# A change to a kernel

A Trainium2 kernel in raw Bass. Each change is traced through the code before it is run; then its result is given, and at the end why.

## The inputs

From the reference program:

~~~python
D_MODEL = 1024
BATCH = 1
SEQ = 512
DEPTH = 2
HEAD_DIM = 64
MLA_HEADS = 8
MLA_NOPE = 64
MLA_ROPE = 32
MLA_V = 64
MLA_Q_LORA = 384
MLA_KV_LORA = 256
ROPE_THETA = 10000.0
SWA_HEADS = 8
SWA_KV_HEADS = 2
SWA_WINDOW = 128
REL_BUCKETS = 32
REL_MAX_DIST = 128
FOX_HEADS = 16
D_FF = 4 * D_MODEL
D_PLE = 256
BLOCK_Q = 128
DN_ALPHA = (2 * DEPTH) ** 0.25
DN_BETA = (8 * DEPTH) ** -0.25
NORM_EPS = 1e-5
NEG_INF = -1e30
N_EVEN = (DEPTH + 1) // 2
N_ODD = DEPTH // 2
EVEN_SPLIT = (MLA_Q_LORA, MLA_KV_LORA, MLA_ROPE, SWA_HEADS * HEAD_DIM,
              SWA_KV_HEADS * HEAD_DIM, SWA_KV_HEADS * HEAD_DIM)
EVEN_IN = MLA_Q_LORA + MLA_KV_LORA + MLA_ROPE + (SWA_HEADS + 2 * SWA_KV_HEADS) * HEAD_DIM
EVEN_MIX = MLA_HEADS * MLA_V + SWA_HEADS * HEAD_DIM
ODD_SPLIT = (FOX_HEADS * HEAD_DIM, FOX_HEADS * HEAD_DIM, FOX_HEADS * HEAD_DIM, FOX_HEADS)
ODD_IN = 3 * FOX_HEADS * HEAD_DIM + FOX_HEADS
ODD_MIX = FOX_HEADS * HEAD_DIM
DEPTH_2 = 1
CHUNK = 64
HEAD_SIZE = 64
def setup_inputs(seed=0):
    out = dict(first_inputs(seed))
    for name, value in second_inputs(seed + 1).items():
        if name != "x":
            out[name + "_2"] = value
    return out
def setup_inputs(seed=0):
    import zlib
    import numpy as np
    out = dict(_drawn_inputs(seed))
    spreads = {}
    factors = {'rel_bias': 2.815,
     'ev_q_norm': 8.0,
     'ev_kv_norm': 8.0,
     'ev_sinks': 60.774,
     'ple_b_gate': 8.0,
     'b_gate_2': 3.838,
     'aaa_a0_2': 4.518,
     'k_k_2': 41.613,
     'k_a_2': 4.059,
     'ln_x_g_2': 4.556,
     'ln_x_b_2': 8.0,
     'conv_b_2': 5.172,
     'conv_ln_g_2': 3.585,
     'conv_ln_b_2': 8.0,
     'norm_ff_g_2': 3.524}
    for name, (base, spread) in spreads.items():
        noise = np.random.default_rng([zlib.crc32(name.encode()), seed]).standard_normal(out[name].shape)
        drawn = base * np.exp(spread * noise) if base else spread * noise
        out[name] = __import__('jax').numpy.asarray(drawn.astype(out[name].dtype))
    for name, factor in factors.items():
        out[name] = (out[name] * factor).astype(out[name].dtype)
    return out
~~~

## The kernel

This version passes the check below. Parts that the changes do not touch are left out, as marked.

~~~python
from contextlib import ExitStack
import numpy as np
import concourse.bass as bass
from concourse import mybir
F32 = mybir.dt.float32
F32R = mybir.dt.float32r
ALU = mybir.AluOpType
ACT = mybir.ActivationFunctionType
AX = mybir.AxisListType.X
P = 128
T = 512
D = 1024
NC = D // P
NB = T // P
# ... lines 15 to 18 left out
MLA_SCALE = 96 ** -0.5
HEAD_SCALE = 64 ** -0.5
class Idx:
    def __init__(self, turn, k):
        self.turn, self.k = turn, k
    def __add__(self, n):
        return Idx(self.turn, self.k + n)
    @property
    def v(self):
        return self.turn * 4 + self.k
    def over4(self):
        return self.turn + self.k // 4
    def over2(self):
        return self.turn * 2 + self.k // 2
# ... lines 33 to 47 left out
        self.rms = 0
# ... lines 49 to 74 left out
class Chain:
    def __init__(self, eng, sem):
        self.eng, self.sem, self.n, self.turn, self.per = eng, sem, 0, 0, 0
    def link(self, ins):
        self.n += 1
        ins.then_inc(self.sem, 1)
        self.eng.wait_ge(self.sem, self.turn * self.per + self.n)
    def lagged(self, ins):
        self.n += 1
        ins.then_inc(self.sem, 1)
        self.eng.wait_ge(self.sem, self.turn * self.per + self.n - 1)
# ... lines 86 to 99 left out
def build(nc, A, n_panels, b2_start):
    ctx = ExitStack()
    with ctx:
        def sb(name, shape, dt=F32, at=ctx):
            return at.enter_context(nc.sbuf_tensor("sb_" + name, shape, dt))
        def sem(name):
            return ctx.enter_context(nc.semaphore(name))
# ... lines 107 to 113 left out
        ident = sb("ident", [P, P])
        ones = sb("ones", [P, P])
# ... lines 116 to 119 left out
        sq = sb("sq", [P, 2, T])
        eps = sb("eps", [P, 16])
        w4 = sb("w4", [P, 4 * T])
        s1, s1c, sd, rs = (w4[:, i * T:(i + 1) * T] for i in range(4))
# ... lines 124 to 126 left out
        tok_var, tok_sd, tok_inv = by_tok[:, 32:40], by_tok[:, 40:48], by_tok[:, 48:56]
        psum = ctx.enter_context(nc.psum_tensor("banks", [P, 8, T], F32))
        def pcol(name, c=0):
            o = PAR[name][0]
            if isinstance(c, Idx):
                c = c.v
            return par[:, o + c:o + c + 1] if isinstance(c, int) else par[:, bass.ds(c + o, 1)]
# ... lines 134 to 140 left out
        with ExitStack() as part:
            qa = sb("qa", [P, 4, T], F32, part)
            ka = sb("ka", [P, 4, T], F32, part)
            va = sb("va", [P, NB, T], F32, part)
            vs = sb("vs", [P, NB, P], F32, part)
# ... lines 146 to 150 left out
            with ExitStack() as swa:
# ... lines 152 to 156 left out
                bias = [a[:, :, :].rearrange("p a (b n) -> p (a b) n", b=2) for a in (t2, sq)]
# ... lines 158 to 188 left out
        cu, em, rn, kkn = s1, s1c, sd, rs
        tap_slots = [s1, s1c, sd, rs, t2[:, 1, :], s1c, sd]
        y_squares = [sq[:, 0, :], sq[:, 1, :], t2[:, 0, :], t2[:, 1, :]]
# ... lines 192 to 206 left out
        decay_rows = nc.dram_tensor("decay_rows", [16, T], F32, kind="Internal")
        panel_in = [sem(f"panel_in{i}") for i in range(SLOTS)]
        hi_ready, lo_ready = sem("hi_ready"), sem("lo_ready")
        panel_done, mid_done = sem("panel_done"), sem("mid_done")
        bank_free = [sem("bank0_free"), sem("bank1_free")]
# ... lines 212 to 217 stand in the diff
        s1_ready, mu_done, d_ready, sq_ready, sq_used = (sem(n) for n in (
            "s1_ready", "mu_done", "d_ready", "sq_ready", "sq_used"))
        sd_ready, t_ready, nhi_ready = sem("sd_ready"), sem("t_ready"), sem("nhi_ready")
        pp_in, ph_ready, pl_ready, xn_ready, xnh_ready = (sem(n) for n in (
            "pp_in", "ph_ready", "pl_ready", "xn_ready", "xnh_ready"))
        s_ready, nm_ready, exp_done, rc_done, p_ready, pt_ready, pt_copied, v_done, ohi_done = (sem(n) for n in (
            "s_ready", "nm_ready", "exp_done", "rc_done", "p_ready", "pt_ready", "pt_copied", "v_done", "ohi_done"))
        lat_sq, lat_ss, lat_sd, lat_t, lat_h, lat_l = (sem(n) for n in (
            "lat_sq", "lat_ss", "lat_sd", "lat_t", "lat_h", "lat_l"))
        snk_ready, brow_ps, brow_out, bias_in, fox_a, fox_b, rows_out, decay_in, const_set = (sem(n) for n in (
            "snk_ready", "brow_ps", "brow_out", "bias_in", "fox_a", "fox_b", "rows_out", "decay_in", "const_set"))
        brow_mm, fox_bias_in, mask_set, bias_set = sem("brow_mm"), sem("fox_bias_in"), sem("mask_set"), sem("bias_set")
        scaled, wk_in, wk_set, lora_h, lora_l, m_done, mrg_h, cw_in, yz, ysg = (sem(n) for n in (
            "scaled", "wk_in", "wk_set", "lora_h", "lora_l", "m_done", "mrg_h", "cw_in", "yz", "ysg"))
        lora_z, lora_t = sem("lora_z"), sem("lora_t")
        tap_ready, tap_used = sem("tap_ready"), sem("tap_used")
        qa_copied, qa_rotated = sem("qa_copied"), sem("qa_rotated")
        p_second = sem("p_second")
        y_total, y_low = sem("y_total"), sem("y_low")
        pair_pe, pair_act, pair_dve = sem("pair_pe"), sem("pair_act"), sem("pair_dve")
        post_pe, post_act, post_dve = sem("post_pe"), sem("post_act"), sem("post_dve")
        half_pe, half_act, half_dve, half_pool = sem("half_pe"), sem("half_act"), sem("half_dve"), sem("half_pool")
        stored, h_low, inverse_in, inverse_out = sem("stored"), sem("h_low"), sem("inverse_in"), sem("inverse_out")
        rms_hi, rms_sq, rms_sq_used, rms_ss, rms_sd, h2_ready, fin_ready = (sem(n) for n in (
            "rms_hi", "rms_sq", "rms_sq_used", "rms_ss", "rms_sd", "h2_ready", "fin_ready"))
        ln_part, ln_shift, ln_d, ln_sq, ln_sq_used, ln_sums, ln_early, ln_late, ln_mean, ln_var, ln_inv, ln_sub = (sem(n) for n in (
            "ln_part", "ln_shift", "ln_d", "ln_sq", "ln_sq_used", "ln_sums", "ln_early", "ln_late", "ln_mean", "ln_var", "ln_inv",
            "ln_sub"))
        ln_mean_spread, ln_inv_spread, ln_hi, ln_low_even = (sem(n) for n in (
# ... lines 247 to 256 left out
        def tile_of(kind, units, j):
            u, q = divmod(j, NB)
            return u, NB - 1 - q if kind != "swa" and u == units - 1 else q
        def second(kind, t):
            return t - (4 * NB if kind == "fox" else 0)
# ... lines 262 to 271 left out
        def _(sp):
            for s in range(SLOTS):
                sp.dma_start(raw[:, s, :], A["w"][s]).then_inc(panel_in[s], 16)
                sp.dma_start(x[:, 2 * s:2 * s + 2, :], A["xT"][:, 2 * s:2 * s + 2, :]).then_inc(x_in[s], 16)
                if s == 0:
                    sp.dma_start(par[:, :], A["par"]).then_inc(par_in, 16)
                    sp.dma_start(ident[:, :], A["ident"]).then_inc(par_in, 16)
                    sp.dma_start(mask[:, :], A["mask"]).then_inc(par_in, 16)
            def load(q):
                s = q.k % SLOTS
# ... lines 282 to 291 stand in the diff
        M_W, M_MM, M_P, M_TA, M_TW, M_X, M_Z = M_A, M_DG, M_R, M_BD, M_KD, M_B, M_K
        def both(first, second):
            return slice(first, second + 1, second - first)
        def quad(g, first, second):
            return m_all[:, both(first, second), 4 * g:4 * g + 4, :].rearrange("p s c n -> p c s n")
        def one(g, m):
# ... lines 298 to 320 left out
        def bank(product):
            if product.split(".")[0] in WIDE:
# ... lines 323 to 328 left out
        def each(m):
            return m.unsqueeze(1).broadcast_to([P, 4, 64])
# ... lines 331 to 355 left out
        def _(act):
            w = Walk()
            def split(q, cols=D):
                if isinstance(q.turn, int):
                    if q.v >= n_pan:
                        return
                    if q.v in (B2 + 1, B2 + 3):
                        act.wait_ge(scaled, 1 if q.v == B2 + 1 else 2)
                s = q.k % SLOTS
                act.wait_ge(panel_in[s], q.over4() * 16 + 16)
                if q.k >= SLOTS:
                    act.wait_ge(panel_done, (q + -3).v)
                nc.scalar.copy(wh[:, s, 0:cols], raw[:, s, 0:cols]).then_inc(hi_ready, 1)
            def panels(n, body):
                p0, g0 = w.p, w.g
                def step(j):
                    split(j + (p0 + 3))
# ... lines 373 to 376 left out
            def up():
                u0 = w.u
                def body(j, p, b):
                    act.wait_ge(panel_done, (p + 1).v)
                    act.wait_ge(u_free, (j + (u0 + 1)).v)
                    nc.scalar.activation(sq[:, j.k % 2, :], psum[:, b, :], ACT.Relu).then_inc(bank_free[b], 1)
# ... lines 383 to 386 left out
            def stream_squares(beside=lambda: None):
                n0 = NC * w.ln
                def square(c):
# ... lines 390 to 392 left out
                    nc.scalar.activation(sq[:, c % 2, :], x[:, c, :], ACT.Square).then_inc(ln_sq, 1)
                for j in range(NC):
                    split(Idx(0, w.p + 3))
# ... lines 396 to 402 left out
            def stream_norm(square, bcol, q):
                split(Idx(0, w.p + 3))
                square(NC - 1)
                nc.scalar.activation(by_tok[:, 56:57], eps[:, 0:1], ACT.Sqrt)
                act.wait_ge(ln_var, w.ln + 1)
                nc.scalar.activation(tok_sd, tok_var, ACT.Sqrt, bias=eps[:, 0:1]).then_inc(sd_ready, 1)
                def ring(c):
                    return psum[:, 4 + c % 4, :]
                def high(c):
                    act.wait_ge(t_ready, NC * w.norm + c + 1)
                    ins = nc.scalar.activation(bh[0][:, c, :], ring(c), ACT.Identity, bias=pcol(*bcol(c)))
                    if c % 2 == 0:
                        ins.then_inc(ln_hi, 1)
                def whole(c):
                    if c % 2 == 0:
                        act.wait_ge(ln_low_even, NC // 2 * w.ln + c // 2 + 1)
                    nc.scalar.activation(x[:, c, :], ring(c), ACT.Identity, bias=pcol(*bcol(c))).then_inc(nhi_ready, 1)
# ... lines 420 to 437 left out
            def rms_square(c, slot):
                if c >= 2:
                    act.wait_ge(rms_sq_used, (NC - 1) * w.rms + c - 1)
                nc.scalar.activation(sq[:, slot, :], x[:, c, :], ACT.Square).then_inc(rms_sq, 1)
            def rms_root():
# ... lines 443 to 448 stand in the diff
                    act.wait_ge(bank_free[w.g % 2], w.g // 2 + 1)
                    if gain:
                        nc.scalar.activation(bh[0][:, j, :], x[:, j, :], ACT.Identity, scale=pcol(gain, j)).then_inc(rms_hi, 1)
                    rms_square(j, j % 2)
                    w.p += 1
                    w.g += 1
                rms_root()
            def up_scaled():
                h0, d0 = w.h2, NC * 14 + w.h2
                def body(j, p, b):
                    act.wait_ge(bank_free[b], (j + w.g).over2() + 1)
                    act.wait_ge(opnd_dve, (j + (d0 - 1)).v)
                    h = sq[:, j.k % 2, :]
# ... lines 462 to 465 left out
            def ple_high(layer):
                act.wait_ge(pp_in, 16 * (layer + 1))
                nc.scalar.copy(ph[:, :, :], praw).then_inc(ph_ready, 1)
            def projected(q, i):
# ... lines 470 to 474 left out
                nc.scalar.copy(pj[:, 4 * q + i, :], psum[:, b, :]).then_inc(bank_free[b], 1)
            def ple(layer):
                x0 = NC * w.ple
                act.wait_ge(nhi_ready, NC * w.norm)
                def body(j, p, b):
                    act.wait_ge(panel_done, (p + 1).v)
                    nc.scalar.activation(psum[:, 6, :], psum[:, b, :], ACT.Sigmoid,
                                         bias=pcol("ple_b", j + NC * layer)).then_inc(bank_free[b], 1)
                    act.wait_ge(xn_ready, (j + (x0 + 1)).v)
                    nc.scalar.copy(bh[1][:, j.v, :], x[:, j.v, :]).then_inc(xnh_ready, 1)
                if layer == 0:
                    panels(NC, body)
                else:
                    for j in range(NC):
                        split(Idx(0, w.p + 3))
                        b = w.g % 2
                        act.wait_ge(panel_done, w.p + 1)
                        nc.scalar.activation(psum[:, 6, :], psum[:, b, :], ACT.Sigmoid,
                                             bias=pcol("ple_b", j + NC * layer)).then_inc(bank_free[b], 1)
                        act.wait_ge(xn_ready, j + x0 + 1)
                        if j:
                            act.wait_ge(rms_sq_used, j)
                        nc.scalar.activation(sq[:, 1, :], x[:, j, :], ACT.Square).then_inc(rms_sq, 1)
                        nc.scalar.activation(bh[1][:, j, :], x[:, j, :], ACT.Identity,
                                             scale=pcol("norm_mix", j)).then_inc(xnh_ready, 1)
# ... lines 500 to 502 left out
            def attention(kind, units, chunk0):
                t0, g0 = w.t, w.g
                def exps(j):
# ... lines 506 to 510 left out
                    for e in range(2):
                        act.wait_ge(nm_ready, 2 * t + e + 1)
                        nc.scalar.activation(pa[:, ring, e, 0:width], psum[:, score_bank(kind, t, e), 0:width], ACT.Exp,
                                             scale=1.0 if kind == "mla" else -1.0, bias=nm[:, ring, e:e + 1],
                                             accum_out=sm[:, ring, e:e + 1]).then_inc(exp_done, 1)
                    if kind == "swa":
                        for e in range(2):
                            k = u + 4 * e
                            last = nc.scalar.activation(se[:, ring, e:e + 1], nm[:, ring, e:e + 1], ACT.Exp, bias=sink[:, k:k + 1])
                        last.then_inc(snk_ready, 1)
                def high(j):
                    if j % NB == NB - 1:
                        u = j // NB
                        act.wait_ge(v_done, t0 + j + 1)
                        nc.scalar.copy(bh[0][:, chunk0 + u, :], psum[:, (g0 + u) % 2, :]).then_inc(ohi_done, 1)
                def scaled_second(j):
# ... lines 527 to 533 left out
                    nc.scalar.activation(p_e, p_e, ACT.Copy, scale=rc[:, ring, 1:2]).then_inc(p_second, 1)
# ... lines 535 to 537 left out
            def layer0_in():
# ... lines 539 to 542 left out
                for q, c in ((0, 0), (1, 1), (2, None), (3, 2), (4, 3), (5, 4)):
                    split(Idx(0, w.p + 3))
                    if c is not None:
                        b = w.g % 2
                        act.wait_ge(panel_done, w.p + 1)
                        nc.scalar.copy(lat[:, c, :], psum[:, b, :]).then_inc(bank_free[b], 1)
                        square(c, w.g)
                    if q == 3:
                        act.wait_ge(brow_ps, 1)
                        act.dma_start(scratch.ap(), brow[:, :].unsqueeze(1).broadcast_to([8, P, SWA_F])).then_inc(brow_out, 16)
                    w.p += 1
                    w.g += 1
                def queries_and_key(q):
                    b = w.g % 2
                    act.wait_ge(panel_done, w.p + 1)
                    if q == 0:
                        nc.scalar.copy(kw[:, :], psum[:, b, :]).then_inc(bank_free[b], 1)
                    else:
                        nc.scalar.activation(qw[:, q - 1, :], psum[:, b, :], ACT.Copy, scale=HEAD_SCALE).then_inc(bank_free[b], 1)
                    w.p += 1
                    w.g += 1
                def high(c):
                    act.wait_ge(lat_t, c + 1)
                    nc.scalar.copy(lath[:, c, :], lat[:, c, :]).then_inc(lat_h, 1)
# ... lines 567 to 570 left out
                nc.scalar.activation(sd, psum[:, 2, :], ACT.Sqrt, bias=eps_col["rms1"], scale=4.0).then_inc(lat_sd, 1)
                nc.scalar.activation(s1c, psum[:, 3, :], ACT.Sqrt, bias=eps_col["rms1"], scale=1024 / 384).then_inc(lat_sd, 1)
# ... lines 573 to 588 left out
            def mla_in(grp):
# ... lines 590 to 593 left out
                for t in range(4):
# ... lines 595 to 598 left out
                    nc.scalar.activation(qa[0:64, t, :], psum[0:64, (w.g + 2 + t) % 2, :], ACT.Copy,
                                         scale=MLA_SCALE).then_inc(qa_copied, 1)
# ... lines 601 to 617 left out
            def token_major(dst, b, p):
                act.wait_ge(panel_done, p)
                nc.scalar.copy(dst, psum[:, b, :].rearrange("p (a n) -> p a n", a=NB)).then_inc(bank_free[b], 1)
            split(Idx(0, 0))
            for c in range(NC):
                act.wait_ge(x_in[c // 2], 16)
                nc.scalar.copy(bh[1][:, c, :], x[:, c, :]).then_inc(xh0, 1)
            split(Idx(0, 1))
            split(Idx(0, 2))
            act.dma_start(relb[:, :], A["relb"]).then_inc(bias_in, 16)
            act.dma_start(oneh[:, :], A["oneh"]).then_inc(bias_in, 16)
            act.dma_start(negm[:, :], A["negm"]).then_inc(bias_in, 16)
            act.dma_start(sink[:, :], A["sink"].partition_broadcast(P)).then_inc(bias_in, 16)
            act.dma_start(rope[:, :], A["rope"]).then_inc(par_in, 16)
            act.wait_ge(par_in, 64)
            nc.scalar.copy(ident_r[:, :], ident[:, :])
            nc.scalar.copy(mask_r[:, :], mask[:, :]).then_inc(mask_set, 1)
# ... lines 635 to 661 left out
            nc.scalar.activation(ft[:, 0, :], psum[:, b, :], ACT.Identity, bias=fox_bias[:, 0:1]).then_inc(bank_free[b], 1)
# ... lines 663 to 667 left out
            nc.scalar.activation(ft[:, 2, :], ft[:, 1, :], ACT.Exp, scale=-1.0).then_inc(act_step, 1)
            act.wait_ge(act_step, 2)
            nc.scalar.activation(ft[:, 1, :], ft[:, 2, :], ACT.Ln, bias=1.0).then_inc(fox_a, 1)
            act.wait_ge(fox_b, 1)
            act.dma_start(decay_rows.ap(), fc[0:16, :]).then_inc(rows_out, 16)
            for grp in range(GROUPS):
                p0, g0 = w.p, w.g
                def queries(j, p, b):
                    act.wait_ge(panel_done, (p + 1).v)
                    nc.scalar.activation(qa[:, j.v, :], psum[:, b, :], ACT.Copy, scale=HEAD_SCALE).then_inc(bank_free[b], 1)
# ... lines 678 to 699 left out
            act.dma_start(wm[:, :, :], A["wm"]).then_inc(wk_in, 16)
            act.dma_start(o64[:, :], A["o64"]).then_inc(wk_in, 16)
            split(Idx(0, B2 + 3))
            rms_root()
            def h_high(c):
                act.wait_ge(t_ready, NC * w.norm + c + 1)
                nc.scalar.copy(bh[0][:, c, :], psum[:, 5 + 2 * (c % 2), :]).then_inc(nhi_ready, 1)
            act.wait_ge(inverse_in, 1)
            nc.scalar.copy(psum[:, 4, :], rs).then_inc(inverse_out, 1)
# ... lines 709 to 714 left out
            nc.scalar.copy(psum[64:128, 6, :], la[64:128, :]).then_inc(lora_t, 1)
            act.wait_ge(lora_t, 1)
            nc.scalar.copy(lh[0][:, :], psum[:, 6, :]).then_inc(lora_h, 1)
# ... lines 718 to 727 left out
            def decay_tanh(c):
                act.wait_ge(mid_done, m0 + max(2 * c, 1))
                b = tile_bank(c, 0)
                nc.scalar.activation(lw, psum[:, b, :], ACT.Tanh, bias=half_b[:, c:c + 1], scale=0.5).then_inc(bank_free[b], 1)
            def rate_tanh(c):
# ... lines 733 to 737 left out
                nc.scalar.activation(la, psum[:, b, :], ACT.Tanh, bias=half_b[:, 8 + c:9 + c], scale=0.5).then_inc(bank_free[b], 1)
# ... lines 739 to 813 left out
            nc.scalar.activation(rn, kkn, ACT.Tanh, scale=0.5).then_inc(lora_t, 1)
            decays(0)
            act.wait_ge(lora_z, 3)
            nc.scalar.copy(lh[1][:, :], kkn).then_inc(lora_h, 1)
# ... lines 818 to 824 left out
            act.dma_start(cw[:, :, :], A["cw"]).then_inc(cw_in, 16)
            g0 = w.g
            def late_taps(c, some):
                for i in some:
# ... lines 829 to 831 left out
                    nc.scalar.activation(tap_slots[i], ub[:, tap:tap + T], ACT.Identity,
                                         scale=cw[:, c, tap:tap + 1]).then_inc(tap_ready, 1)
            def sigmoid(j, p, b):
# ... lines 835 to 838 left out
                if j.k % 2 == 0:
                    act.wait_ge(panel_done, (p + 1).v)
                    act.wait_ge(bank_free[1 - b], (j + (g0 - 3)).over2() + 1)
                    nc.scalar.activation(sq[:, j.k // 2, :], psum[:, b, :], ACT.Sigmoid,
                                         bias=pcol("b_gate", j.over4()) if j.k else 0.0).then_inc(bank_free[b], 1)
# ... lines 844 to 851 left out
            def root_and_copy():
                nc.scalar.activation(snap, eps[:, 0:1], ACT.Sqrt)
                act.wait_ge(y_total, 1)
                nc.scalar.activation(sd, psum[:, 3, :], ACT.Sqrt, bias=eps_col[True]).then_inc(sd_ready, 1)
                act.wait_ge(inverse_in, 2)
                nc.scalar.copy(psum[:, 4, :], rs).then_inc(inverse_out, 1)
            def gate_of(c):
# ... lines 859 to 861 left out
                nc.scalar.activation(psum[:, 5 + 2 * (c % 2), :], y[:, c, :], ACT.Sigmoid, bias=pcol("cln_b", c)).then_inc(ysg, 1)
            def high_of(c):
                act.wait_ge(yz, c + 1)
                nc.scalar.copy(bh[1][:, c, :], psum[:, 5 + 2 * (c % 2), :]).then_inc(nhi_ready, 1)
            for j in range(NC):
                split(Idx(0, w.p + 3))
# ... lines 868 to 871 left out
                nc.scalar.activation(sg[:, j, :], psum[:, b, :], ACT.Sigmoid, bias=pcol("b_gate", NC + j)).then_inc(bank_free[b], 1)
# ... lines 873 to 883 left out
            def merged(j, p, b):
                act.wait_ge(m_done, (j + 1).v)
                nc.scalar.copy(mh[:, j.v, :], mg[:, j.v, :]).then_inc(mrg_h, 1)
            panels(NC, merged)
            residual_squares("norm_ff")
            for part_name in MLP:
# ... lines 890 to 896 stand in the diff
        def _(dve):
            w = Walk()
            chain = Chain(dve, dve_step)
            link = chain.link
            def panels(n, body, links=0):
# ... lines 902 to 908 left out
            def residual(scale):
                def body(j, p, b, g):
                    dve.wait_ge(panel_done, (p + 1).v)
                    nc.vector.scalar_tensor_tensor(x[:, j.v, :], x[:, j.v, :], scale, psum[:, b, :],
                                                   ALU.mult, ALU.add).then_inc(bank_free[b], 1)
                panels(NC, body)
            def residual_streamed(scale, beside=lambda: None):
# ... lines 916 to 926 left out
                def sum_squares(c):
                    dve.wait_ge(ln_sq, n0 + c + 1)
                    a = sq[:, 0, :] if c == 1 else s1c
                    nc.vector.tensor_tensor(s1c, a, sq[:, c % 2, :], ALU.add).then_inc(ln_sq_used, 2 if c == 1 else 1)
                    dve.wait_ge(ln_sq_used, q0 + c + 1)
                for j in range(NC):
# ... lines 933 to 935 left out
                    nc.vector.scalar_tensor_tensor(x[:, j, :], x[:, j, :], scale, psum[:, b, :],
# ... lines 937 to 957 left out
            def up(hb):
                u0, d0 = w.u, w.od
                def body(j, p, b, g):
                    dve.wait_ge(bank_free[b], g.over2() + 1)
                    h = sq[:, j.k % 2, :]
# ... lines 963 to 970 left out
            def norm_streamed(gcol, bcol):
# ... lines 972 to 974 left out
                def scaled_x(c):
# ... lines 976 to 978 left out
                    nc.vector.scalar_tensor_tensor(psum[:, 4 + c % 4, :], x[:, c, :], pcol(*gcol(c)), psum[:, 3, :],
                                                   ALU.mult, ALU.mult).then_inc(t_ready, 1)
                def low(c):
                    dve.wait_ge(ln_hi, NC // 2 * w.ln + c // 2 + 1)
                    nc.vector.scalar_tensor_tensor(bl[0][:, c, :], psum[:, 4 + c % 4, :], pcol(*bcol(c)),
# ... lines 984 to 992 left out
                nc.vector.reciprocal(tok_inv, tok_sd).then_inc(ln_inv, 1)
# ... lines 994 to 1010 left out
            def rms_sum(c, slot):
                if c == NC - 1:
                    return
                dve.wait_ge(rms_sq, NC * w.rms + c + 1)
                new = sq[:, slot, :]
# ... lines 1016 to 1018 left out
                else:
                    ins = nc.vector.tensor_tensor(s1c if c == NC - 2 else so_far, so_far, new, ALU.add)
                ins.then_inc(rms_sq_used, 1)
                dve.wait_ge(rms_sq_used, (NC - 1) * w.rms + c + 1)
            def rms_inverse():
                dve.wait_ge(rms_sd, w.rms + 1)
                link(nc.vector.reciprocal(rs, sd))
                w.rms += 1
            def residual_squares(gain=None):
                for j in range(NC):
                    g = w.g + j
                    b = g % 2
                    dve.wait_ge(panel_done, w.p + j + 1)
                    nc.vector.scalar_tensor_tensor(x[:, j, :], x[:, j, :], 1.0, psum[:, b, :],
                                                   ALU.mult, ALU.add).then_inc(bank_free[b], 1)
                    if gain:
                        dve.wait_ge(rms_hi, j + 1)
                        nc.vector.scalar_tensor_tensor(bl[0][:, j, :], x[:, j, :], pcol(gain, j), bh[0][:, j, :].bitcast(F32),
                                                       ALU.mult, ALU.subtract).then_inc(opnd_dve, 1)
                    rms_sum(j, j % 2)
# ... lines 1039 to 1045 stand in the diff
                    dve.wait_ge(h2_ready, (j + (h0 + 1)).v)
                    dve.wait_ge(panel_done, (p + 1).v)
                    nc.vector.scalar_tensor_tensor(sq[:, j.k % 2, :], psum[:, b, :], 0.0, rs,
                                                   ALU.max, ALU.mult).then_inc(bank_free[b], 1)
                    dve.wait_ge(h2_ready, (j + (h0 + 3)).v)
                    nc.vector.tensor_tensor(bl[hb][:, j.v, :], t2[:, j.k % 2, :], bh[hb][:, j.v, :].bitcast(F32),
# ... lines 1052 to 1058 left out
            def ple(layer):
# ... lines 1060 to 1069 left out
                else:
                    for j in range(NC):
# ... lines 1072 to 1077 left out
                        nc.vector.scalar_tensor_tensor(bl[1][:, j, :], x[:, j, :], pcol("norm_mix", j), bh[1][:, j, :].bitcast(F32),
# ... lines 1079 to 1088 left out
            def scale_lora(q, gains):
# ... lines 1090 to 1092 left out
                if gains[0] == gains[1]:
                    w_s = raw[:, s, :].rearrange("p (k n) -> p k n", k=NC)
                    first = mu + gains[0] * NC
                    factor = par[:, first:first + NC].unsqueeze(2).broadcast_to([P, NC, P])
                else:
                    w_s = raw[:, s, :].rearrange("p (k e n) -> p k e n", k=NC, e=2)
                    factor = par[:, mu:mu + 2 * NC].rearrange("p (e k) -> p k e", e=2).unsqueeze(3).broadcast_to([P, NC, 2, 64])
                nc.vector.tensor_tensor(w_s, w_s, factor, ALU.mult).then_inc(scaled, 1)
            def attention(kind, units, chunk0):
                t0, g0 = w.t, w.g
                def maxima(j):
# ... lines 1104 to 1111 left out
                    for e in range(2):
                        dve.wait_ge(s_ready, 2 * t + e + 1)
                        s_i = psum[:, score_bank(kind, t, e), 0:width]
                        if kind == "swa":
                            last = nc.vector.tensor_tensor_reduce(s_i, s_i, bias[e][:, u, 2 * P - width:2 * P], -1.0, -NEG,
# ... lines 1117 to 1127 left out
                def inverses(j):
# ... lines 1129 to 1134 left out
                    nc.vector.reciprocal(rc[:, ring, :], sm[:, ring, :]).then_inc(rc_done, 1)
# ... lines 1136 to 1150 left out
                def low(j):
                    if j % NB == NB - 1:
                        u = j // NB
                        b = (g0 + u) % 2
                        dve.wait_ge(ohi_done, t0 // NB + u + 1)
# ... lines 1156 to 1207 left out
            nc.vector.memset(eps[:, 1:2], RMS_EPS).then_inc(const_set, 1)
            nc.vector.memset(sq[:, 0, 0:1], 0.0).then_inc(u_free, 2)
            nc.vector.memset(sq[:, 1, 0:1], 0.0).then_inc(h2_ready, 2)
# ... lines 1211 to 1283 left out
            dve.wait_ge(rms_sd, w.rms + 1)
            nc.vector.reciprocal(rs, sd).then_inc(inverse_in, 1)
# ... lines 1286 to 1297 left out
            def lora_out(i, dst):
                dve.wait_ge(panel_done, w.p + i + 1)
                b = (w.g + i) % 2
                nc.vector.tensor_tensor(dst, psum[:, b, :], rs, ALU.mult).then_inc(bank_free[b], 1)
# ... lines 1302 to 1398 left out
            def half(n):
# ... lines 1400 to 1431 left out
                V.scalar_tensor_tensor(sq[:, 1, :], psum[:, b, :], 64.0, zv, ALU.mult, ALU.mult).then_inc(bank_free[b], 1)
# ... lines 1433 to 1478 left out
            def branches(c):
                def gated(i, dst, slot):
# ... lines 1481 to 1483 left out
                    V.tensor_tensor(dst, psum[:, b, :], sq[:, slot, :], ALU.mult).then_inc(bank_free[b], 1)
# ... lines 1485 to 1515 left out
            V.tensor_copy(s1c, psum[:, 6, :]).then_inc(s1_ready, 1)
# ... lines 1517 to 1519 left out
            def add_square(c):
# ... lines 1521 to 1526 left out
                else:
                    V.tensor_tensor(s1c if c == NC - 1 else so_far, so_far, new, ALU.add).then_inc(sq_used, 1)
# ... lines 1529 to 1535 left out
            V.reciprocal(rs, sd).then_inc(inverse_in, 1)
            dve.wait_ge(inverse_in, 2)
            def scaled_y(c):
                V.scalar_tensor_tensor(y[:, c, :], y[:, c, :], pcol("cln_g", c), rs if c < 2 else psum[:, 4, :],
                                       ALU.mult, ALU.mult).then_inc(t_ready, 1)
            def gated_y(c):
                b = psum[:, 5 + 2 * (c % 2), :]
                dve.wait_ge(ysg, c + 1)
                V.scalar_tensor_tensor(b, y[:, c, :], pcol("cln_b", c), b, ALU.add, ALU.mult).then_inc(yz, 1)
# ... lines 1545 to 1568 left out
            w.od += NC
            residual_squares("norm_ff")
            for part_name in MLP:
                if part_name[0] == "U":
                    up_scaled(1 + int(part_name[1]) % 2)
                elif part_name == "D3":
# ... lines 1575 to 1582 stand in the diff
            w = Walk()
            def low(q, cols=D):
                if isinstance(q.turn, int) and q.v >= n_pan:
                    return
                s = q.k % SLOTS
                pool.wait_ge(hi_ready, (q + 1).v)
# ... lines 1589 to 1602 left out
            def ple_in(layer):
                pool.wait_ge(v_done, w.t)
                pool.dma_start(praw, A["pT"][:, 2 * layer:2 * layer + 2, :]).then_inc(pp_in, 16)
            def attention(kind, units):
                for j in range(NB * units):
# ... lines 1608 to 1612 left out
                    for e in range(heads):
                        p_e = pa[:, ring, e, 0:width]
                        nc.gpsimd.tensor_tensor(p_e, p_e, rc[:, ring, e:e + 1].broadcast_to([P, width]),
                                                ALU.mult).then_inc(p_ready, 2 // heads)
                w.t += NB * units
# ... lines 1618 to 1645 left out
            pool.dma_start(fox_bias[:, :], A["bf"]).then_inc(fox_bias_in, 16)
# ... lines 1647 to 1662 left out
            def half(n):
                started(pool, n, half_pe, half_act)
                last_decay = ep[:, :, 64:65].broadcast_to([P, 8, 64])
# ... lines 1666 to 1670 left out
                st.did(half_pool, "dg", nc.gpsimd.tensor_tensor(
                    m_all[:, M_DG, :, :], eye[:, :].unsqueeze(1).broadcast_to([P, 8, 64]), last_decay, ALU.mult))
# ... lines 1673 to 1700 left out
                    if i > 1:
                        pool.wait_ge(tap_used, c * 6 + (i - 1))
                    nc.gpsimd.tensor_tensor(s1, s1, tap_slots[i], ALU.add).then_inc(tap_used, 1)
            turns(pool, 4 * NC, late_taps)
            w.p += 4 * NC
            panels(NC)
# ... lines 1707 to 1712 stand in the diff
            def three(out, hi_a, lo_a, hi_b, lo_b, first, last):
                nc.tensor.matmul(out, hi_a, hi_b, start=first, stop=False)
                nc.tensor.matmul(out, hi_a, lo_b, start=False, stop=False)
                return nc.tensor.matmul(out, lo_a, hi_b, start=False, stop=last)
            def bank_wait(b, g):
# ... lines 1718 to 1762 left out
            def token_major(bo):
# ... lines 1764 to 1767 left out
                for tb in range(NB):
                    r = slice(tb * P, tb * P + P)
# ... lines 1770 to 1776 left out
            def token_major_wide(bo):
                for half_k in range(2):
                    s = w.p % SLOTS
                    pe.wait_ge(lo_ready, w.p + 1)
                    for tb in range(NB):
                        g = w.g + tb // 2
# ... lines 1783 to 1808 left out
            def norm_mean():
                pe.wait_ge(s1_ready, w.mean + 1)
                w.mean += 1
                nc.tensor.matmul(psum[:, 2, :], ones[:, :], s1c, start=True, stop=True).then_inc(mu_done, 1)
            def rms_total():
                pe.wait_ge(rms_sq_used, (NC - 1) * (w.rms + 1))
                nc.tensor.matmul(psum[:, 3, :], ones[:, :], s1c, start=True, stop=False)
                pe.wait_ge(rms_sq, NC * (w.rms + 1))
                nc.tensor.matmul(psum[:, 3, :], ones[:, :], sq[:, 1, :], start=False, stop=True).then_inc(rms_ss, 1)
                w.rms += 1
# ... lines 1819 to 1831 left out
            def panels_and_sums(bo, late=0):
# ... lines 1833 to 1843 left out
                tokens(3, 8, s1c).then_inc(ln_early, 1)
# ... lines 1845 to 1847 left out
                tokens(6, 8, sq[:, (NC - 1) % 2, :]).then_inc(ln_late, 1)
# ... lines 1849 to 1859 left out
            def filled_norm(layer):
# ... lines 1861 to 1863 left out
                for t in range(4):
# ... lines 1865 to 1874 left out
                    if t == 0:
                        pe.wait_ge(ln_inv, w.ln)
                        along_tokens(3, tok_inv).then_inc(ln_inv_spread, 1)
# ... lines 1878 to 2107 left out
            def half(n):
# ... lines 2109 to 2113 left out
                def product(name, *outs, needs=(), gs=range(2)):
                    for g in gs:
# ... lines 2116 to 2120 left out
                        for j in range(4):
                            for e in range(2):
                                r = slice(64 * e, 64 * e + 64)
                                for o, terms in enumerate(outs):
                                    for t, (a, b) in enumerate(terms):
# ... lines 2126 to 2137 left out
                                        last = nc.tensor.matmul(out, lhs, rhs, start=(t == 0), stop=(t == len(terms) - 1),
                                                                skip_group_check=True)
# ... lines 2140 to 2172 left out
                def grown(ch):
                    for r in head_parts():
                        for i, (a, b) in enumerate(((M_BT, M_TW), (M_KT, M_VT))):
                            last = nc.tensor.matmul(bank(f"c{ch}")[r, 0, :], m_all[r, a, ch, :], m_all[r, b, ch, :], start=(i == 0),
                                                    stop=(ch == 0 and i == 1), skip_group_check=True)
                    return last
                def carried(ch):
                    for r in head_parts():
                        last = nc.tensor.matmul(bank(f"c{ch}")[r, 0, :], m_all[r, M_MM, ch, :], m_s[r, ch, :], start=False, stop=True,
                                                skip_group_check=True)
                    st.did(half_pe, f"c{ch}", last)
                def output(ch):
                    for r in head_parts():
# ... lines 2186 to 2188 left out
                        for i, (a, b) in enumerate(terms):
                            last = nc.tensor.matmul(o_bank[r, ch, :], a, b, start=(i == 0), stop=(i == len(terms) - 1),
                                                    skip_group_check=True)
# ... lines 2192 to 2234 left out
            nc.tensor.matmul(psum[:, 3, :], ones[:, :], s1c, start=True, stop=True).then_inc(y_total, 1)
# ... lines 2236 to 2239 left out
            arriving(0, in_order(opnd_dve, w.od), rms_total)
            w.od += NC
            for part_name in MLP:
                q = int(part_name[1])
                if part_name[0] == "U":
                    panels(NC - 2 * (q == 0), 0)
                    if q == 0:
                        w.d0 = w.od
# ... lines 2248 to 2254 stand in the diff
def filled(a):
    while a.shape[1] < D:
        a = np.concatenate([a, a[:, :D - a.shape[1]]], axis=1)
    return a
def tiles(m):
# ... lines 2260 to 2308 left out
        cols, before = slice(c * P, c * P + P), slice(max(c - 1, 0) * P, max(c, 1) * P)
# ... lines 2310 to 2319 left out
def layout(I):
    stream, third_layer = weight_stream(I)
    A = {"w": stream}
# ... lines 2323 to 2347 left out
    A["bf"] = np.tile(I["od_b_f"][0], 8).reshape(P, 1)
# ... lines 2349 to 2357 left out
def kernel(**inputs):
# ... lines 2359 to 2362 left out
    A = {n: nc.dram_tensor(n, a.shape, mybir.dt.from_np(a.dtype), kind="ExternalInput").ap() for n, a in arrays.items()}
    A["out"] = nc.dram_tensor("out", (P, NC, T), F32, kind="ExternalOutput").ap()
# ... lines 2365 to 2367 left out
~~~

## The check

Each version is built for the chip and then run in the instruction-level simulator with its race detector on. The run must end, and the outputs must be finite and agree with the reference within bounds. A version can fail by a data race, a semaphore race, a deadlock, NaN or inf, wrong values, a read of memory that it has not written, or a refusal by the build. The simulator fills memory that was never written with NaN and refuses most reads of bytes that still belong to an earlier tile.

## Change 1, to the kernel above

~~~diff
--- before.py
+++ after.py
@@ -212,6 +212,8 @@
         opnd_dve, opnd_pool = sem("opnd_dve"), sem("opnd_pool")
         dve_step, act_step, pool_step = sem("dve_step"), sem("act_step"), sem("pool_step")
         par_in = sem("par_in")
+        fin_root, fin_inverse, fin_spread, fin_copy, fin_gain, fin_pool = (sem(n) for n in (
+            "fin_root", "fin_inverse", "fin_spread", "fin_copy", "fin_gain", "fin_pool"))
         x_in = [sem(f"x_in{i}") for i in range(4)]
         xh0 = sem("x_hi_ready")
         u_free = sem("u_free")
@@ -282,10 +284,19 @@
                 sp.wait_ge(lo_ready, (q + -3).v)
                 sp.dma_start(raw[:, s, :], A["w"][q.v]).then_inc(panel_in[s], 16)
             turns(sp, n_pan - SLOTS, lambda j: load(j + SLOTS))
-            for c in range(0, NC, 2):
-                sp.wait_ge(fin_ready, c + 2)
-                sp.dma_start(A["out"][:, c:c + 2, :], x[:, c:c + 2, :]).then_inc(stored, 16)
-            sp.wait_ge(stored, 16 * (NC // 2))
+            def store(c, n):
+                sp.dma_start(A["out"][:, c:c + n, :], x[:, c:c + n, :]).then_inc(stored, 16)
+            sp.wait_ge(fin_ready, 2)
+            store(2, 2)
+            sp.wait_ge(fin_pool, 2)
+            store(0, 2)
+            sp.wait_ge(fin_ready, 4)
+            store(4, 2)
+            sp.wait_ge(fin_ready, 5)
+            store(6, 1)
+            sp.wait_ge(fin_ready, 6)
+            store(7, 1)
+            sp.wait_ge(stored, 16 * 5)
         LEVELS = (2, 4, 8, 16, 32)
         WIDE = ("lr", "kr", "tt", "mp")
         (M_AT, M_BT, M_LT, M_RB, M_A, M_DG, M_R, M_B, M_K, M_AK, M_RK, M_KT, M_VT, M_BD, M_KD, M_T, M_OFF) = range(17)
@@ -443,6 +454,20 @@
                 act.wait_ge(rms_ss, w.rms + 1)
                 nc.scalar.activation(sd, psum[:, 3, :], ACT.Sqrt, bias=eps[:, 1:2]).then_inc(rms_sd, 1)
                 w.rms += 1
+            def last_residual_squares():
+                for j in range(NC):
+                    split(Idx(0, w.p + 3))
+                    act.wait_ge(bank_free[w.g % 2], w.g // 2 + 1)
+                    rms_square(j, j % 2)
+                    if j < 2:
+                        nc.scalar.activation(x[:, j, :], x[:, j, :], ACT.Identity, scale=pcol("norm_fin", j)).then_inc(fin_gain, 1)
+                    w.p += 1
+                    w.g += 1
+                act.wait_ge(rms_ss, w.rms + 1)
+                nc.scalar.activation(tok_sd[:, 0:4], psum[:, 3:7, 0], ACT.Sqrt, bias=eps[:, 1:2]).then_inc(fin_root, 1)
+                w.rms += 1
+                act.wait_ge(fin_spread, 2)
+                nc.scalar.copy(rs, psum[:, 7, :]).then_inc(fin_copy, 1)
             def residual_squares(gain=None):
                 for j in range(NC):
                     split(Idx(0, w.p + 3))
@@ -890,7 +915,7 @@
                 if part_name[0] == "U":
                     up_scaled()
                 elif part_name == "D3":
-                    residual_squares()
+                    last_residual_squares()
                 else:
                     only_split(NC)
         @block.vector
@@ -1039,7 +1064,8 @@
                 w.p += NC
                 w.g += NC
                 w.od += NC if gain else 0
-                rms_inverse()
+                if gain:
+                    rms_inverse()
             def up_scaled(hb):
                 h0 = w.h2
                 def body(j, p, b, g):
@@ -1575,8 +1601,11 @@
                     residual_squares()
                 else:
                     residual(1.0)
-            for c in range(NC):
-                nc.vector.scalar_tensor_tensor(x[:, c, :], x[:, c, :], pcol("norm_fin", c), rs,
+            dve.wait_ge(fin_root, 1)
+            nc.vector.reciprocal(tok_inv[:, 0:4], tok_sd[:, 0:4]).then_inc(fin_inverse, 1)
+            dve.wait_ge(fin_spread, 1)
+            for c in range(2, NC):
+                nc.vector.scalar_tensor_tensor(x[:, c, :], x[:, c, :], pcol("norm_fin", c), psum[:, 2, :],
                                                ALU.mult, ALU.mult).then_inc(fin_ready, 1)
         @block.gpsimd
         def _(pool):
@@ -1707,6 +1736,10 @@
             panels(NC)
             panels(NC)
             panels(8 * NC)
+            pool.wait_ge(fin_gain, 2)
+            pool.wait_ge(fin_copy, 1)
+            for c in range(2):
+                nc.gpsimd.tensor_tensor(x[:, c, :], x[:, c, :], rs, ALU.mult).then_inc(fin_pool, 1)
         @block.tensor
         def _(pe):
             w = Walk()
@@ -2248,7 +2281,20 @@
                 else:
                     pe.wait_ge(opnd_dve, w.d0 + NC * (q + 1))
                     panels(NC, 1 + q % 2)
-            rms_total()
+            pe.wait_ge(rms_sq_used, (NC - 1) * (w.rms + 1))
+            for tb in range(NB):
+                nc.tensor.matmul(psum[:, 3 + tb, 0:2], s1c[:, tb * P:tb * P + P], ones[:, 0:2], start=True, stop=False,
+                                 skip_group_check=True)
+            pe.wait_ge(rms_sq, NC * (w.rms + 1))
+            for tb in range(NB):
+                last = nc.tensor.matmul(psum[:, 3 + tb, 0:2], sq[:, 1, tb * P:tb * P + P], ones[:, 0:2], start=False, stop=True,
+                                        skip_group_check=True)
+            last.then_inc(rms_ss, 1)
+            pe.wait_ge(fin_inverse, 1)
+            for b in (2, 7):
+                for tb in range(NB):
+                    last = nc.tensor.transpose(psum[:, b, tb * P:tb * P + P], tok_inv[:, tb:tb + 1].broadcast_to([P, P]), ident[:, :])
+                last.then_inc(fin_spread, 1)
 def dense(m):
     k, n = m.shape
     return m.reshape(k // P, P, n // P, P).transpose(2, 1, 0, 3).reshape(n // P, P, k // P * P)
~~~

### Trace

1. The diff, hunk by hunk.
 - Six semaphores are added: fin_root, fin_inverse, fin_spread, fin_copy, fin_gain, fin_pool.
 - SP: four stores of two chunks become five stores, in the order 2-3, 0-1, 4-5, 6, 7. They are gated by fin_ready and fin_pool, and the last wait is 80 on stored.
 - ACT: last_residual_squares scales x chunks 0 and 1 in place, takes a root over banks 3..6 column 0 into tok_sd[:, 0:4], and copies bank 7 into rs.
 - ACT: D3 calls the new function.
 - DVE: rms_inverse now runs only with a gain.
 - DVE tail: a reciprocal into tok_inv[:, 0:4], then chunks 2..7 multiplied by bank 2.
 - Pool: chunks 0 and 1 multiplied by rs.
 - PE: token-major sums into banks 3..6, then eight transposes into banks 2 and 7.

2. Semaphores. Each new name has one incrementing engine: fin_root, fin_copy and fin_gain on ACT, fin_inverse on DVE, fin_spread on PE, fin_pool on Pool. The printed `sem(...)` lists plus six stay well under the chip's 256. The left-out lists cannot be totalled.

3. ACT loop, j = 0. The wait `bank_free[w.g % 2]` at `w.g // 2 + 1` is met by the DVE instruction that wrote x[:, 0, :]. The square then reads x[:, 0, :] into sq slot 0, and the Identity overwrites x[:, 0, :] with the gain. Could the overwrite get ahead of the square's read? The skill's PSUM page says ScalarE's queue is strict FIFO, and both instructions stream the same chunk in the same order, so likely not; but no wait or drain stands between the two, and whether the race detector accepts queue order alone for this pair is left open. This is a write after a read, not a read of a fresh result. The stale-read warning on the Vector page concerns read-after-write, which does not occur here, since the Identity reads what DVE wrote and not what Square wrote.

4. Does DVE touch chunk 0 or 1 after `bank_free`? With no gain, residual_squares skips the bl line, and rms_sum reads only sq and the running sum. The tail loop is `range(2, NC)`. The only other accesses are Pool's, behind fin_gain 2, and the store's. No conflict.

5. Middle and last trips. For j = 3, rms_square waits for rms_sq_used at 7r + 2, so DVE has consumed slot 1 from c = 1. For j = 7 the wait is 7r + 6, so c = 5 has been consumed before slot 1 is rewritten. DVE writes s1c at c = 6, raising the count to 7r + 7, and returns for c = 7. Slot 1 therefore stays with square 7 until PE reads it.

6. PE sums. `rms_sq_used` at 7(r+1) covers the finished s1c. Four matmuls with stationary [128,128] and moving ones[:, 0:2] write two columns in each of banks 3, 4, 5 and 6, start=True. After rms_sq 8(r+1), four more with start=False add square 7. Does one group's start clear another's bits? Each group owns its own bank, and the clear covers one 2 KiB bank, so no. Row t of bank 3+tb gets the partition sum for token 128·tb+t times the value in ones. That is the same factor the former ones product applied, and the same eps bias follows. rms_ss rises on the last matmul, and matmuls complete in program order.

7. The root. `psum[:, 3:7, 0]` is [128,4] with a step of one bank, and tok_sd[:, 0:4] is [128,4]. The partition comes from dim 0 and the later dim steps within the partition. Column 0 of all four banks was written. The skill's advanced page allows one instruction to read several PSUM banks. PE then waits for fin_inverse, so no PE write meets this read.

8. Removing the DVE inverse. The wait on rms_sd and the write of rs disappear with it. Does any reader still need them? The tail now uses bank 2, Pool uses the copy in rs, and the norm_ff call has a gain and keeps its inverse. The printed tail has no later use of DVE's w.rms.

9. DVE reciprocal. fin_root 1 orders tok_sd before the read. PE reads tok_inv only after fin_inverse 1. Old PE reads of tok_inv belong to the earlier streamed norms, separated by the whole MLP chain of opnd_dve and panel_done.

10. Transposes. The input is tok_inv column tb broadcast to [128,128], so element [k, i] is inv[k], and its transpose [i, k] is inv[k]. Bank 2 columns 128·tb..128·tb+127 hold the inverses by token in every partition, which is the layout the rs product had. Output and input are both fp32, and the four blocks fill 512 columns. A later block may clear written bits of the bank, but nothing accumulates there and data is not cleared. The identity is the fp32 `ident`, loaded at the start.

11. Banks during the spread. fin_spread 1 comes after the fourth transpose into bank 2, and DVE then reads bank 2 while PE fills bank 7. Those are different banks. ACT waits for fin_spread 2 before reading bank 7. DVE on 2 and ACT on 7 also do not collide. Old users of 4 and 5, such as gated_y and high_of, precede the MLP and reach PE through nhi_ready and later opnd_dve counts; the last old user of 7 is rms_sum in D3, which reaches PE through rms_sq_used. The residual reads use banks 0 and 1, outside 3..6.

12. rs. ACT writes it after fin_spread 2. Its former readers are DVE's up_scaled products, which precede the reciprocal that raises fin_inverse, and PE waited for that. Pool reads after fin_copy 1. Pool touches only SBUF operands of matching [128,512] shape, as it must.

13. Pool and x. fin_gain 2 covers both scaled chunks. Result: x·gain·inv, the former formula. fin_pool reaches 2 after chunk 1, and a wait for 2 needs both instructions complete. Result: x·gain·inv, the former formula reordered. fin_pool reaches 2 after chunk 1, and a wait for 2 needs both instructions complete.

14. Tail counts on DVE: c = 2 gives fin_ready 1, c = 3 gives 2, c = 5 gives 4, c = 6 gives 5, c = 7 gives 6. SP's waits 2, 4, 5, 6 guard chunks 2-3, 4-5, 6, 7. The five stores add 80, matching `16 * 5`, and all eight chunks are written once. ACT's reads of x in the squares precede DVE's overwrites through rms_sq, PE, fin_root and fin_spread.

15. Is there a cycle? The chain is squares, PE sums, ACT root, DVE reciprocal, PE transposes, then ACT copy and DVE tail, Pool, SP. Each link waits only backwards. Pool enters after its panels and SP after its loads.

16. Weighing. No fault is found. The riskiest new access is the in-place gain on x[:, 0:2], closed against DVE and Pool by the bank_free wait before it and `pool.wait_ge(fin_gain, 2)` after it. The left-out definition of by_tok leaves slight doubt. The forecast is a pass.

Verdict before the run: it passes the check (chance of passing: 88 in 100).

### Result

The version passed the check.

## Why change 1 passed

A near version failed with a data race:

~~~text
PsumBankConflict: PSUM bank conflict (core 0): Activation READ(banks) and the earlier DVE READ(banks) both use PSUM bank 2, partitions 0-31, and nothing orders them: the earlier instruction is DVE instruction #2049 and engine Activation is only synchronized with DVE instructions through #2043.
[cut]
~~~

From that version to this one:

~~~diff
--- before.py
+++ after.py
@@ -467,6 +467,6 @@
                 nc.scalar.activation(tok_sd[:, 0:4], psum[:, 3:7, 0], ACT.Sqrt, bias=eps[:, 1:2]).then_inc(fin_root, 1)
                 w.rms += 1
-                act.wait_ge(fin_spread, 1)
-                nc.scalar.copy(rs, psum[:, 2, :]).then_inc(fin_copy, 1)
+                act.wait_ge(fin_spread, 2)
+                nc.scalar.copy(rs, psum[:, 7, :]).then_inc(fin_copy, 1)
             def residual_squares(gain=None):
                 for j in range(NC):
@@ -2292,7 +2292,8 @@
             last.then_inc(rms_ss, 1)
             pe.wait_ge(fin_inverse, 1)
-            for tb in range(NB):
-                last = nc.tensor.transpose(psum[:, 2, tb * P:tb * P + P], tok_inv[:, tb:tb + 1].broadcast_to([P, P]), ident[:, :])
-            last.then_inc(fin_spread, 1)
+            for b in (2, 7):
+                for tb in range(NB):
+                    last = nc.tensor.transpose(psum[:, b, tb * P:tb * P + P], tok_inv[:, tb:tb + 1].broadcast_to([P, P]), ident[:, :])
+                last.then_inc(fin_spread, 1)
 def dense(m):
     k, n = m.shape
~~~

The place most likely to break is where the spread inverse is read by two engines. DVE multiplies chunks 2 to 7 by `psum[:, 2, :]`, while ACT moves the same values to `rs` for Pool. No semaphore orders these two readers against each other, and none is needed here, because ACT reads `psum[:, 7, :]`. The loop `for b in (2, 7)` fills both banks and raises fin_spread once per bank. DVE starts at 1, while PE may still write bank 7. ACT's `act.wait_ge(fin_spread, 2)` holds it until bank 7 is complete.

In the near version ACT waited for 1 and copied `psum[:, 2, :]`. The message names that conflict: Activation READ and DVE READ of bank 2, with DVE instruction #2049 unordered and ordering only through #2043. The DVE read is likely one of the six tail products; the ordering point is likely the reciprocal that raises fin_inverse, reached through PE.

The deciding rule is in the message and in the Trainium skill's PSUM page: two engines may not use one bank and quadrant at once, and two reads collide too. Ordering both readers behind the PE write does not order them with each other. The page reports wrong read data from such collisions on trn2; this pair on a chip is not run.

The trace in hindsight. Step 11 decided it: "DVE on 2 and ACT on 7 also do not collide" is the separation that the near version lacked. The recounted values hold: 7r+2 and 7r+6 for the squares, fin_ready up to 6, five stores for 80. No printed line refutes a step. Step 2's "well under" 256 was a guess, as it admits that the left-out lists cannot be totalled; the build's acceptance settles it. Step 11 gave old users of 4, 5 and 7 but not of banks 2, 3 and 6, and partly rested on left-out lines; the clean run settles both for the simulator. Step 16 ranked the in-place gain as riskiest, though the near run failed at the shared bank.

To carry over. When a change lets a second engine read a PSUM result, check whether both readers can use the same bank and quadrant at once, even when both wait for the writer; a copy in another bank, with its own count, separates them.
